# A change to a kernel

A Trainium2 kernel in raw Bass. Each change is traced through the code before it is run; then its result is given, and at the end why.

## The inputs

From the reference program:

~~~python
D_MODEL = 1024
BATCH = 1
SEQ = 256
DEPTH = 2
CHUNK = 64
Q_BLOCK = 128
PLE_DIM = 256
MLA_HEADS = 16
MLA_Q_LORA = D_MODEL // 2
MLA_KV_LORA = D_MODEL // 4
MLA_NOPE = 128
MLA_ROPE = 64
MLA_V = 128
ROPE_THETA = 10000.0
GLA_HEADS = 4
GLA_QK = D_MODEL // 2
GLA_VD = D_MODEL
GLA_DK = GLA_QK // GLA_HEADS
GLA_DV = GLA_VD // GLA_HEADS
GLA_GATE_RANK = 16
GLA_TAU = 16.0
D_FF = 2816
CONV_W = 3
N_MLA = (DEPTH + 1) // 2
N_GLA = DEPTH // 2
DN_ALPHA = (2 * DEPTH) ** 0.25
DN_BETA = (8 * DEPTH) ** -0.25
EPS = 1e-5
NEG_INF = -1e30
N_META = 16
N_A = DEPTH // 2
N_B = DEPTH - N_A
N_HEADS = 8
HEAD_DIM = D_MODEL // N_HEADS
CONV_WIDTH = 3
BLOCK = 128
PAD = (-N_META) % BLOCK
LN_EPS = 1e-5
DEEPNORM_ALPHA = (2 * DEPTH) ** 0.25
DEEPNORM_BETA = (8 * DEPTH) ** -0.25
NEG_INF_2 = -1e30
_drawn_inputs = setup_inputs
def setup_inputs(seed=0):
    out = dict(first_inputs(seed))
    for name, value in second_inputs(seed + 1).items():
        if name != "x":
            out[name + "_2"] = value
    return out
def setup_inputs(seed=0):
    import zlib
    import numpy as np
    out = dict(_drawn_inputs(seed))
    spreads = {}
    factors = {'mla_q_norm': 8.0,
     'mla_kv_norm': 8.0,
     'mla_w_uk': 2.784,
     'gla_b_a': 5.992,
     'gla_o_norm': 33.534,
     'ln1_g': 3.667,
     'ln1_b': 3.928,
     'ln2_g': 3.893,
     'ln2_b': 3.982,
     'ffn_conv_b': 8.0,
     'ple_b_gate': 54.844,
     'f_bias_2': 60.552}
    for name, (base, spread) in spreads.items():
        noise = np.random.default_rng([zlib.crc32(name.encode()), seed]).standard_normal(out[name].shape)
        drawn = base * np.exp(spread * noise) if base else spread * noise
        out[name] = __import__('jax').numpy.asarray(drawn.astype(out[name].dtype))
    for name, factor in factors.items():
        out[name] = (out[name] * factor).astype(out[name].dtype)
    return out
~~~

## The kernel

This version passes the check below. Parts that the changes do not touch are left out, as marked.

~~~python
from contextlib import ExitStack
import numpy as np
import concourse.bass as bass
from concourse import mybir
F32 = mybir.dt.float32
F32R = mybir.dt.float32r
I32 = mybir.dt.int32
ALU = mybir.AluOpType
ACT = mybir.ActivationFunctionType
AX_X = mybir.AxisListType.X
P = 128
D = 1024
KD = D // P
SEQ = 256
META = 16
T = META + SEQ
TOK = slice(META, T)
# ... lines 18 to 21 left out
SLOTS = 7
AHEAD = 4
CHUNK = 64
# ... lines 25 to 33 left out
PHASES = [("mla_in", 7), ("mla_qr", 2), ("mla_qn", 4), ("mla_kn", 2), ("mla_v", 2), ("mla_mid", 10), ("mla_oa", 8), ("mla_ob", 8)]
# ... lines 35 to 49 left out
def mla_source(half, what, i):
    return 7 + 10 * half + MLA_HALF[what] + i
# ... lines 52 to 59 left out
for _i, _s in enumerate(["init", "ln0", "ln1", "ple0", "ln2", "ln3", "ple1", "ln4", "ln5", "ln6", "ln7", "ln8"]):
# ... lines 61 to 73 left out
NPAR = 0
# ... lines 75 to 79 left out
NCON = 0
# ... lines 81 to 83 left out
def token_blocks(cw):
    if cw.start:
        return [(META, P), (META + P, P)]
# ... lines 87 to 93 left out
def ffn_cols(f):
    return slice(0, T) if f in (2, 3) else TOK
def build(nc, stream, xT, metaT, pT, pos, params, consts, causal, wa2, out):
    ctx = ExitStack()
    with ctx:
        def sb(name, shape, dt=F32):
            return ctx.enter_context(nc.sbuf_tensor(name, shape, dt))
        def sem(name):
            return ctx.enter_context(nc.semaphore(name))
        raw_at = -(-nc.sbuf_base // 32) * 32
        raw = sb("raw", [P, SLOTS, UNIT])
        w_hi = sb("w_hi", [P, SLOTS, UNIT], F32R)
        w_lo = nc.alloc_sbuf_tensor_at("w_lo", [P, SLOTS, UNIT], F32R, offset=raw_at)
        x = sb("x", [P, KD, T])
        y = sb("y", [P, KD, T])
        a_hi = sb("a_hi", [P, KD, T], F32R)
        a_lo = sb("a_lo", [P, KD, T], F32R)
# ... lines 111 to 120 left out
        par = sb("par", [P, NPAR])
        con = sb("con", [P, NCON])
# ... lines 123 to 126 left out
        icol = sb("icol", [P, 4], I32)
        ps = ctx.enter_context(nc.psum_tensor("ps", [P, 8, 512], F32))
# ... lines 129 to 135 left out
        ident = con[:, CCOL["ident"]:CCOL["ident"] + P]
        suffix = con[:, CCOL["suffix"]:CCOL["suffix"] + P]
        swap = con[:, CCOL["swap"]:CCOL["swap"] + P]
        chunk_of = con[:, CCOL["chunk_of"]:CCOL["chunk_of"] + 2]
        def pcol(name, i=0):
            return par[:, COL[name] + i:COL[name] + i + 1]
        def ccol(name):
            return con[:, CCOL[name]:CCOL[name] + 1]
# ... lines 144 to 181 left out
        posi = view(tmp, 1664, SEQ).bitcast(I32)
# ... lines 183 to 188 left out
        g_aT = view(tmp, 0, SEQ)
        g_S = view(tmp, 256, 4, 256)
        g_dec = view(tmp, 1280, 4, 4)
        g_bn = view(tmp, 1296, 8, 6)
        g_mv = view(tmp, 1344, 8, 2)
        g_rstd = view(tmp, 1360, 2, 4)
        vT = view(tmp, 0, 2, T)
        mask_a = view(tmp, 544, 416)
        sm_a = view(tmp, 544, 3, 416)
        pt_a = view(tmp, 1792, 2, 384)
        ptm_a = view(tmp, 2560, 2, SEQ)
        row_mean = cols[:, 20:23]
        row_var = cols[:, 24:27]
        row_c = cols[:, 28:32]
        cq_col = view(cols, 44, 2, 8)
        w_landed = [sem(f"w_landed{i}") for i in range(SLOTS)]
        w_hi_ready = sem("w_hi_ready")
        w_lo_ready = sem("w_lo_ready")
        unit_done = sem("unit_done")
        in_x, in_meta, in_pos, in_par, in_con, in_p, in_causal, in_wa2, out_done = (
            sem(n) for n in ("in_x", "in_meta", "in_pos", "in_par", "in_con", "in_p", "in_causal", "in_wa2", "out_done"))
        zeroed = sem("zeroed")
        x_hi_ready = sem("x_hi_ready")
        x_split = sem("x_split")
        meta_split = sem("meta_split")
        h_hi_ready = sem("h_hi_ready")
        h_split = sem("h_split")
        act_step = sem("act_step")
        dve_step = sem("dve_step")
        pool_step = sem("pool_step")
        y_ready = sem("y_ready")
        sq_ready = sem("sq_ready")
        sums_ready = sem("sums_ready")
        stats_ready = sem("stats_ready")
        mean_ready = sem("mean_ready")
        rstd_ready = sem("rstd_ready")
        mean_spread = sem("mean_spread")
        rstd_spread = sem("rstd_spread")
        down_tile = sem("down_tile")
        var_ready = sem("var_ready")
# ... lines 229 to 303 left out
        c_ready = sem("c_ready")
        v_zeroed = sem("v_zeroed")
        q_spread = sem("q_spread")
        mask_ready = sem("mask_ready")
        cq_ready = sem("cq_ready")
        cq_copied = sem("cq_copied")
        aq_copied = sem("aq_copied")
        cols_of = {name: slice(0, T) if name in ("ffn2", "conv", "ffn3") else TOK for name in LN}
        pooled_of = {name: 7 if name.startswith("ffn") else 6 for name in LN}
        def each_unit(phase, body, n=None, first=0):
            n = n or dict(PHASES)[phase]
            base = BASE[phase] + first
            for i in range(n):
                body(base + i, (base + i) % BANKS, i, i // 2, i % BANKS)
        block = ctx.enter_context(nc.Block())
        @block.sync
        def _(sp):
# ... lines 321 to 328 stand in the diff
                load(u)
            for n in range(KD):
                sp.wait_ge(x_ready, 9 * (KD - 1) + n + 1)
                sp.dma_start(out[n * P:(n + 1) * P, :], x[:, n, TOK]).then_inc(out_done, 16)
            sp.wait_ge(out_done, 16 * KD)
        @block.scalar
        def _(act):
            def hi(u):
                if u < UNITS:
                    act.wait_ge(w_landed[u % SLOTS], 16 * (u // SLOTS + 1))
                    nc.scalar.activation(w_hi[:, u % SLOTS, :], raw[:, u % SLOTS, :], ACT.Copy).then_inc(w_hi_ready, 1)
            def hi_next(u):
                hi(u + AHEAD)
            steps = [0]
            def link(ins):
                steps[0] += 1
                ins.then_inc(act_step, 1)
# ... lines 346 to 355 left out
            def warm(func):
                spare(func)
            def layer_norm(k, cw, after=None):
                blocks, rows = len(token_blocks(cw)), token_blocks(cw)[0][1]
                act.wait_ge(var_ready, k + 1)
                nc.scalar.activation(row_var[0:rows, 0:blocks], row_var[0:rows, 0:blocks], ACT.Sqrt).then_inc(std_ready, 1)
                if after is not None:
                    hi_next(after)
                for n in range(KD):
# ... lines 365 to 368 left out
                    if k < 9:
                        nc.scalar.activation(a_hi[:, n, cw], y[:, n, cw], ACT.Identity, scale=pcol("ln_g", KD * k + n),
                                             bias=pcol("ln_b", KD * k + n)).then_inc(x_hi_ready, 1)
            def exponentials(a, w0, w1, sm):
                at = 4 * (a % 2)
                act.wait_ge(maxed, a + 1)
                for b, part in ((0, slice(0, w0)), (1, slice(w0, w0 + w1))):
# ... lines 376 to 378 left out
            def ffn(f):
# ... lines 380 to 382 left out
                def up(u, slot, i, j, r):
                    jb = r // 2
                    if conv:
                        act.wait_ge(unit_done, u + 1)
                        tap, done = ((f_tg, gate_tap), (f_tu, up_tap))[r % 2]
                        nc.scalar.activation(tap[:, jb, 0:n_cols], ps[:, slot, 0:n_cols], ACT.Identity,
                                             scale=par[:, bass.ds(COL["conv_w"] + (3 * f + 2) * 2 * NF + i, 1)],
                                             bias=par[:, bass.ds(COL["conv_b"] + f * 2 * NF + i, 1)]).then_inc(done, 1)
# ... lines 391 to 400 left out
                    if r % 2 == 1:
                        act.wait_ge(h_ready, f * NF + j + 1)
                        nc.scalar.activation(h_hi[:, bass.ds(j, 1), cw], f_h[:, jb:jb + 1, 0:n_cols],
                                             ACT.Copy).then_inc(h_hi_ready, 1)
                def down(u, slot, i, j, r):
                    hi_next(u)
                warm(ACT.Gelu_apprx_tanh if conv else ACT.Silu)
                each_unit(f"up{f}", up)
                warm(ACT.Sqrt)
# ... lines 410 to 413 left out
                each_unit(f"down{f}", down, 10)
                squares(k, range(4), cw)
                hi_next(BASE[f"down{f}"] + 10)
                each_unit(f"down{f}", down, 10, 11)
# ... lines 418 to 426 left out
            def projected(l, i):
                u = BASE[f"proj{l}"] + i
                act.wait_ge(unit_done, u + 1)
                for b in range(2):
                    two = pp[:, 4 * i + 2 * b:4 * i + 2 * b + 2, :].rearrange("p a b -> p (a b)")
                    nc.scalar.activation(two, ps[:, 4 + b, :], ACT.Copy).then_inc(pp_copied, 1)
            def embedding(l):
                warm(ACT.Sigmoid)
                u = BASE[f"gate{l}"]
                for n in range(KD):
# ... lines 437 to 440 left out
                    for m in ([n - 1] if 0 < n < KD - 1 else [n - 1, n] if n else []):
                        act.wait_ge(px_ready, KD * l + m + 1)
                        nc.scalar.activation(b_hi[:, m, TOK], x[:, m, TOK], ACT.Copy).then_inc(x_hi_ready, 1)
                    hi_next(u + n)
            def load_p(l):
                act.dma_start(p_raw, pT[l].rearrange("(k p) t -> p k t", p=P)).then_inc(in_p, 16)
            def split_p(l):
                act.wait_ge(in_p, 16 * (l + 1))
                for n in range(2):
                    nc.scalar.activation(b_hi[:, n, TOK], p_raw[:, n, :], ACT.Copy).then_inc(p_hi, 1)
            def plain(phase, k, cw, per=1):
                early = 3 if per == 1 else 0
                for i in range(early):
                    hi_next(BASE[phase] + i)
                last = dict(PHASES)[phase] - 1
                for i in range(last + 1):
                    if early <= i < last or i == last and per > 1:
                        hi_next(BASE[phase] + i)
                    if i == last - 1 and per == 1:
# ... lines 460 to 480 stand in the diff
                if n < 6:
                    nc.scalar.activation(c_raw[:, n, :], ps[:, (u + n) % BANKS, 0:SEQ], ACT.Copy).then_inc(c_copied, 1)
                    nc.scalar.activation(c_sq[:, n, :], ps[:, (u + n) % BANKS, 0:SEQ], ACT.Square).then_inc(c_copied, 1)
                else:
                    nc.scalar.activation(kr_raw, ps[:, (u + n) % BANKS, 0:SEQ], ACT.Copy).then_inc(c_copied, 1)
                if n < 6:
                    hi_next(u + n)
                if n == 2:
                    act.wait_ge(rope_arg, 1)
                    nc.scalar.activation(sinT, sinT, ACT.Sin).then_inc(rope_tab, 1)
                    nc.scalar.activation(cosT, cosT, ACT.Sin).then_inc(rope_tab, 1)
                    warm(ACT.Sqrt)
            act.wait_ge(c_var, 2)
            nc.scalar.activation(row_c, row_c, ACT.Sqrt).then_inc(c_std, 1)
            for n in range(6):
                act.wait_ge(c_normed, n + 1)
                nc.scalar.activation(b_hi[:, n, TOK], c_raw[:, n, :], ACT.Copy).then_inc(c_hi, 1)
            hi_next(u + 6)
            def two_tiles(dst, i, bank):
                return nc.scalar.activation(dst[:, 2 * i:2 * i + 2, :].rearrange("p a b -> p (a b)"), ps[:, bank, :], ACT.Copy)
# ... lines 501 to 510 left out
            def mla_value(u, i, banks):
                act.wait_ge(unit_done, u + 1)
                for m in range(2):
                    nc.scalar.activation(vm[:, m, 512 * i:512 * i + 512], ps[:, banks[m], :], ACT.Copy).then_inc(v_copied, 1)
            warm(ACT.Exp)
# ... lines 516 to 533 left out
            for i in range(18):
# ... lines 535 to 549 left out
                if i < 16:
# ... lines 551 to 553 left out
                    nc.scalar.activation(pt_m[:, i % 2, :], ps[:, 6, 0:384], ACT.Copy).then_inc(turned_sb, 1)
                if 1 <= i <= 16:
                    act.wait_ge(mixed, i)
                    nc.scalar.activation(h_hi[:, i - 1, TOK], ps[:, 7, 0:SEQ], ACT.Copy).then_inc(h_hi_ready, 1)
            warm(ACT.Sqrt)
# ... lines 559 to 566 left out
            act.dma_start(g_wa2[0:32, :], wa2).then_inc(in_wa2, 16)
# ... lines 568 to 576 left out
            for m in range(2):
                nc.scalar.activation(g_k[:, m, :], ps[:, m, :], ACT.Copy).then_inc(gk_copied, 1)
# ... lines 579 to 588 left out
            for m in range(2):
                nc.scalar.activation(g_v[:, m, 0:512], ps[:, 2 + m, :], ACT.Copy).then_inc(gv_copied, 1)
# ... lines 591 to 599 left out
            for m in range(2):
                nc.scalar.activation(g_v[:, m, 512:1024], ps[:, m, :], ACT.Copy).then_inc(gv_copied, 1)
            for i in range(4):
                u = BASE["gla_q"] + i
                act.wait_ge(unit_done, u + 1)
                nc.scalar.activation(g_q[:, i, :], ps[:, (u + 2) % BANKS, 0:SEQ], ACT.Copy, scale=GLA_SCALE).then_inc(gq_copied, 1)
                hi_next(u)
            def gate_r(n):
                act.wait_ge(unit_done, BASE["gla_r"] + n + 1)
                nc.scalar.activation(g_rs[:, n, :], ps[:, n % 2, 0:SEQ],
                                     ACT.Copy if n in (3, 4) else ACT.Silu).then_inc(gr_ready, 1)
# ... lines 611 to 613 left out
            def gla_high(t):
                act.wait_ge(go_h, t + 1)
                nc.scalar.activation(h_hi[:, t, TOK], g_h[:, t, :], ACT.Copy).then_inc(h_hi_ready, 1)
            for n in range(6):
# ... lines 618 to 621 left out
                if n == 2:
                    warm(ACT.Sqrt)
# ... lines 624 to 637 left out
            warm(ACT.Sqrt)
# ... lines 639 to 647 left out
            layer_norm(LN["ffn2"], slice(0, T))
            for i in range(24):
                u, n = BASE["conv_in"] + i, i // 3
                act.wait_ge(unit_done, u + 1)
                if i % 3 == 0:
                    nc.scalar.activation(f_tg[:, n % 2, :], ps[:, u % BANKS, 0:T], ACT.Copy).then_inc(cg_copied, 1)
                hi_next(u)
                if i % 3 == 2:
                    act.wait_ge(hc_ready, n + 1)
                    nc.scalar.activation(h_hi[:, n, :], f_h[:, n % 2, :], ACT.Copy).then_inc(h_hi_ready, 1)
            plain("conv_out", LN["conv"], slice(0, T))
            layer_norm(LN["conv"], slice(0, T))
            ffn(3)
            layer_norm(LN["ffn3"], slice(0, T))
            for n in range(8):
                u = BASE["kv_k"] + n
                act.wait_ge(unit_done, u + 1)
                nc.scalar.activation(k_sh[:, n, :], ps[:, u % BANKS, 0:T], ACT.Copy).then_inc(ks_copied, 1)
                hi_next(u)
            for n in range(8):
# ... lines 668 to 671 left out
                nc.scalar.activation(vT[:, n % 2, :], ps[:, u % BANKS, 0:T], ACT.Copy).then_inc(vT_copied, 1)
# ... lines 673 to 680 left out
            act.dma_start(mask_a, causal).then_inc(in_causal, 16)
            ffn(4)
            layer_norm(LN["ffn4"], TOK)
            warm(ACT.Exp)
            def query(n):
                u = BASE["att_q"] + n
                act.wait_ge(unit_done, u + 1)
                nc.scalar.activation(a_q[:, n, :], ps[:, ATT_Q_BANK[n], 0:SEQ], ACT.Copy, scale=ATT_SCALE).then_inc(aq_copied, 1)
# ... lines 689 to 691 left out
            for i in range(-2, 9):
# ... lines 693 to 699 left out
                if 0 <= i < 8:
# ... lines 701 to 703 left out
                    nc.scalar.activation(pt_a[:, a % 2, :], ps[:, 6 + a % 2, 0:384], ACT.Copy).then_inc(turned_sb, 1)
                    nc.scalar.activation(ptm_a[:, a % 2, :], ps[:, 2 + a % 2, SEQ:512], ACT.Copy).then_inc(turned_sb, 1)
                if 1 <= i:
                    act.wait_ge(mixed, a)
                    nc.scalar.activation(h_hi[:, i - 1, TOK], ps[:, 2 + (a - 1) % 2, 0:SEQ], ACT.Copy).then_inc(h_hi_ready, 1)
            warm(ACT.Sqrt)
# ... lines 710 to 747 left out
        def _(dve):
            def lo(u):
                if u < UNITS:
                    dve.wait_ge(w_hi_ready, u + 1)
                    nc.vector.tensor_tensor(w_lo[:, u % SLOTS, :], raw[:, u % SLOTS, :], w_hi[:, u % SLOTS, :].bitcast(F32),
                                            ALU.subtract).then_inc(w_lo_ready, 1)
            def lo_next(u):
                lo(u + AHEAD)
# ... lines 756 to 763 left out
            def layer_norm(k, cw, split):
                n_cols = cw.stop - cw.start
                blocks, rows = len(token_blocks(cw)), token_blocks(cw)[0][1]
                mean, spread = row_mean[0:rows, 0:blocks], row_var[0:rows, 0:blocks]
                def summed(bank, base):
                    return ps[0:rows, bank, base:base + blocks * P].rearrange("p (b w) -> p b w", w=P)[:, :, 0]
# ... lines 770 to 796 left out
                for n in range(KD):
                    if k < 9:
                        dve.wait_ge(x_hi_ready, X_SPLIT[split] + n + 1)
                        if n == 0:
                            dve.wait_ge(dve_step, made)
                        nc.vector.tensor_tensor(a_lo[:, n, cw], x[:, n, cw], a_hi[:, n, cw].bitcast(F32),
                                                ALU.subtract).then_inc(x_split, 1)
# ... lines 804 to 837 left out
            def ffn(f):
# ... lines 839 to 842 left out
                def taps(t, jb, slot, i, dve_count):
                    w = COL["conv_w"] + 3 * f * 2 * NF
                    nc.vector.scalar_tensor_tensor(t[:, jb, 1:SEQ], ps[:, slot, 0:SEQ - 1],
                                                   par[:, bass.ds(w + 2 * NF + i, 1)], t[:, jb, 1:SEQ],
                                                   ALU.mult, ALU.add).then_inc(tapped, 1)
                    dve.wait_ge(tapped, dve_count)
                    return nc.vector.scalar_tensor_tensor(t[:, jb, 2:SEQ], ps[:, slot, 0:SEQ - 2],
                                                          par[:, bass.ds(w + i, 1)], t[:, jb, 2:SEQ], ALU.mult, ALU.add)
# ... lines 851 to 877 left out
                if f == 4:
                    dve.wait_ge(in_causal, 16)
# ... lines 880 to 889 left out
                def evict(half, n):
                    if n < 3:
                        dve.wait_ge(down_tile, 6 * f + 3 * half + n + 1)
                    else:
                        dve.wait_ge(unit_done, BASE[f"down{f}"] + 11 * half + 11)
                    residual(LN[f"ffn{f}"], 4 * half + n, 4 * (1 - half) + n, cw)
                each_unit(f"down{f}", down, 10)
# ... lines 897 to 900 left out
                if conv:
                    each_unit(f"down{f}", down, 10, 11)
# ... lines 903 to 907 left out
                else:
                    each_unit(f"down{f}", down, 9, 11)
# ... lines 910 to 919 left out
            def embedding(l):
# ... lines 921 to 923 left out
                for n in range(KD):
# ... lines 925 to 929 left out
                    for m in ([n - 1] if 0 < n < KD - 1 else [n - 1, n] if n else []):
                        dve.wait_ge(x_hi_ready, X_SPLIT[f"ple{l}"] + m + 1)
                        nc.vector.tensor_tensor(b_lo[:, m, TOK], x[:, m, TOK], b_hi[:, m, TOK].bitcast(F32),
                                                ALU.subtract).then_inc(x_split, 1)
                lo_next(u + KD - 1)
            def values(n):
                dve.wait_ge(vt_turned, n + 1)
                dve.wait_ge(v_zeroed, 1)
                nc.vector.tensor_copy(v_sh[0:META, 0, n * P:(n + 1) * P], ps[0:META, 4 + n % 2, 0:P]).then_inc(vs_copied, 1)
# ... lines 939 to 945 left out
            def plain(phase, k, cw, per=1):
                n_units = dict(PHASES)[phase]
                early = 3 if per == 1 else 0
                for i in range(early):
                    lo_next(BASE[phase] + i)
                for i in range(n_units):
                    u = BASE[phase] + i
                    if i % per == per - 1:
                        ahead = i >= 5
                        for back in reversed(range(per)):
                            if ahead:
                                lo_next(u - back)
                        dve.wait_ge(unit_done, u + 1)
                        residual(k, i // per, (u - per + 1) % BANKS, cw)
                        for back in reversed(range(per)):
                            if i - back >= early and not ahead:
                                lo_next(u - back)
# ... lines 963 to 971 stand in the diff
            for u in range(1, AHEAD):
                lo(u)
            u = BASE["mla_in"]
            lo_next(u)
            dve.wait_ge(in_con, 16)
            dve.wait_ge(in_pos, 48)
            link(nc.vector.tensor_copy(posf, posi))
            link(nc.vector.tensor_scalar(cosT, posf, ccol("inv_freq"), None, ALU.mult))
            link(nc.vector.tensor_scalar(rope_a, cosT, float(1 / TWO_PI), MAGIC, ALU.mult, ALU.add))
            link(nc.vector.tensor_scalar(rope_a, rope_a, -MAGIC, None, ALU.add))
            for part in (6.28125, 1.93500518798828125e-3, float(TWO_PI - 6.28125 - 1.93500518798828125e-3)):
                link(nc.vector.scalar_tensor_tensor(cosT, rope_a, -part, cosT, ALU.mult, ALU.add))
            link(nc.vector.tensor_scalar(sinT, cosT, 3.1415925, -3.1415925, ALU.min, ALU.max))
            link(nc.vector.tensor_scalar(rope_b, cosT, float(np.pi / 2), float(TWO_PI), ALU.is_gt, ALU.mult))
            link(nc.vector.scalar_tensor_tensor(cosT, cosT, float(np.pi / 2), rope_b, ALU.add, ALU.subtract))
            nc.vector.tensor_scalar(cosT, cosT, 3.1415925, -3.1415925, ALU.min, ALU.max).then_inc(rope_arg, 1)
            lo_next(u + 1)
            link(nc.vector.tensor_scalar(posi, posi, 6, None, ALU.arith_shift_right))
            link(nc.vector.tensor_scalar(icol[:, 2:4], icol[:, 0:2], 6, None, ALU.arith_shift_right))
            nc.vector.tensor_copy(posf, posi)
            link(nc.vector.tensor_copy(cols[:, 40:42], icol[:, 2:4]))
            nc.vector.tensor_scalar(mask_m[:, 0:P], posf[:, 0:P], cols[:, 40:41], NEG, ALU.is_gt, ALU.mult)
            link(nc.vector.tensor_scalar(mask_m[:, P:384], posf, cols[:, 41:42], NEG, ALU.is_gt, ALU.mult))
            lo_next(u + 2)
            dve.wait_ge(rope_tab, 2)
            link(nc.vector.tensor_scalar(sinT, sinT, ccol("rope_sign"), None, ALU.mult))
            dve.wait_ge(meta_split, 1)
            nc.vector.tensor_tensor(b_lo[:, :, 0:META], x[:, :, 0:META], b_hi[:, :, 0:META].bitcast(F32),
                                    ALU.subtract).then_inc(meta_lo, 1)
            for n in range(3, 6):
                lo_next(u + n)
            dve.wait_ge(c_sums, 1)
            c_summed = ps[:, 6, :].rearrange("p (b w) -> p b w", w=P)[:, :, 0]
            nc.vector.tensor_scalar(row_c[:, 0:2], c_summed[:, 0:2], 1.0 / 512, EPS, ALU.mult, ALU.add).then_inc(c_var, 1)
            nc.vector.tensor_scalar(row_c[:, 2:4], c_summed[:, 2:4], 1.0 / 256, EPS, ALU.mult, ALU.add).then_inc(c_var, 1)
# ... lines 1007 to 1012 stand in the diff
                    nc.vector.scalar_tensor_tensor(c_raw[:, n, :], c_raw[:, n, :], g, ps[:, 6, SEQ * (n // 4):SEQ * (n // 4 + 1)],
                                                   ALU.mult, ALU.mult).then_inc(c_normed, 1)
                if n > 0:
                    dve.wait_ge(c_hi, n)
                    nc.vector.tensor_tensor(b_lo[:, n - 1, TOK], c_raw[:, n - 1, :], b_hi[:, n - 1, TOK].bitcast(F32),
                                            ALU.subtract).then_inc(c_split, 1)
            lo_next(BASE["mla_in"] + 6)
            dve.wait_ge(kr_swapped, 1)
            dve.wait_ge(c_copied, 13)
            dve.wait_ge(c_split, 6)
            nc.vector.tensor_tensor(kr_raw, kr_raw, cosT, ALU.mult)
            link(nc.vector.tensor_tensor(qr_t[:, 0, :], ps[:, 7, 0:SEQ], sinT, ALU.mult))
            dve.wait_ge(zeroed, 3)
            nc.vector.tensor_tensor(krm[0:64, 0, :], kr_raw[0:64, :], qr_t[0:64, 0, :], ALU.add).then_inc(kr_ready, 1)
            nc.vector.tensor_tensor(krm[64:P, 1, :], kr_raw[64:P, :], qr_t[64:P, 0, :], ALU.add).then_inc(kr_ready, 1)
            def rope(half, i, bank):
                dve.wait_ge(qr_swapped, 2 * half + i + 1)
# ... lines 1030 to 1126 left out
            def head_gate(m, t):
                dve.wait_ge(go_turned, m + 1)
                dve.wait_ge(gr_ready, R_SILU[t])
                rows = slice(m * P, (m + 1) * P)
                return nc.vector.scalar_tensor_tensor(g_h[:, t, rows], ps[:, (6, 4)[m] + t // 4, (t % 4) * P:(t % 4 + 1) * P],
                                                      pcol("o_norm", t), g_rs[:, t, rows], ALU.mult, ALU.mult)
# ... lines 1133 to 1175 left out
            layer_norm(LN["ffn2"], slice(0, T), "ln4")
# ... lines 1177 to 1195 left out
            plain("conv_out", LN["conv"], slice(0, T))
            layer_norm(LN["conv"], slice(0, T), "ln5")
            ffn(3)
            layer_norm(LN["ffn3"], slice(0, T), "ln6")
# ... lines 1200 to 1248 left out
        def _(pe):
            def three(dst, wh, wl, xh, xl, first, last):
                nc.tensor.matmul(dst, wh, xh, start=first, stop=False, skip_group_check=True)
                nc.tensor.matmul(dst, wh, xl, start=False, stop=False, skip_group_check=True)
                return nc.tensor.matmul(dst, wl, xh, start=False, stop=last, skip_group_check=True)
            def tile(u, t):
                return w_hi[:, u % SLOTS, t * P:(t + 1) * P], w_lo[:, u % SLOTS, t * P:(t + 1) * P]
            def keep_busy(n, bank=5):
                for _ in range(n):
                    nc.tensor.matmul(ps[:, bank, 0:P], ones[:, :], ones[:, :], start=True, stop=True, skip_group_check=True)
            def whole(cw, src_hi, src_lo, shift=0):
                def body(u, slot, i, j, r):
                    pe.wait_ge(w_lo_ready, u + 1)
                    for k in range(KD):
                        ins = three(ps[:, (slot + shift) % BANKS, 0:cw.stop - cw.start], *tile(u, k), src_hi[:, k, cw], src_lo[:, k, cw],
                                    k == 0, k == KD - 1)
                    ins.then_inc(unit_done, 1)
                return body
            def opening(phase, cw, src_hi, src_lo, split, count, n_units):
                base = BASE[phase]
                pe.wait_ge(w_lo_ready, base + n_units)
# ... lines 1270 to 1276 left out
            def stream_product(phase, cw, src_hi, src_lo, x_stage, n_units=3):
                opening(phase, cw, src_hi, src_lo, x_split, X_SPLIT[x_stage], n_units)
                each_unit(phase, whole(cw, src_hi, src_lo), dict(PHASES)[phase] - n_units, n_units)
            def sums(k, cw, pooled):
                blocks = token_blocks(cw)
                rows = blocks[0][1]
                def column(which, src, first=False, last=False):
                    bank, base = ((6, 0), sum_place(cw))[which]
                    for j, (at, _) in enumerate(blocks):
                        ins = nc.tensor.matmul(ps[0:rows, bank, base + j * P:base + (j + 1) * P], src[:, at:at + rows], ones[:, :],
                                               start=first and j == 0, stop=last, skip_group_check=True)
# ... lines 1288 to 1299 left out
            def spread(k, cw, bank, row, ready, done):
                blocks = token_blocks(cw)
                rows = blocks[0][1]
                pe.wait_ge(ready, k + 1)
                for j, (at, _) in enumerate(blocks):
                    ins = nc.tensor.transpose(ps[:, bank, at - cw.start:at - cw.start + rows],
                                              row[0:rows, j:j + 1].to_broadcast([rows, P]), ident[0:rows, 0:rows])
# ... lines 1307 to 1314 left out
            def spread_c(t):
# ... lines 1316 to 1318 left out
                nc.tensor.matmul(ps[:, 4 + t % 4, 0:T], ident[:, t:t + 1].to_broadcast([P, P]), neg_c,
                                 start=True, stop=True, skip_group_check=True).then_inc(q_spread, 1)
            def turn_c():
                pe.wait_ge(mask_ready, 8)
                for b in range(2):
                    ins = nc.tensor.matmul(ps[:, 4, 8 * b:8 * b + 8], cum_c[0:8, META + b * P:META + (b + 1) * P], ident[0:8, 0:8],
                                           start=True, stop=True, skip_group_check=True)
                ins.then_inc(cq_ready, 1)
            def ffn(f, src_hi, src_lo, x_stage):
# ... lines 1328 to 1330 left out
                opening(f"up{f}", cw, src_hi, src_lo, x_split, X_SPLIT[x_stage], 3)
                for i in range(3, 2 * NF):
                    u = BASE[f"up{f}"] + i
                    whole(cw, src_hi, src_lo)(u, u % BANKS, i, i // 2, i % BANKS)
# ... lines 1335 to 1340 left out
                for half in range(2):
                    bank = 4 * (1 - half)
                    def down(u, slot, i, j, r):
                        pe.wait_ge(w_lo_ready, u + 1)
                        if half == 0:
# ... lines 1346 to 1352 left out
                    u = BASE[f"down{f}"] + 11 * half
                    pe.wait_ge(w_lo_ready, u + 1)
                    pe.wait_ge(h_split, base + (2 if half == 0 else NF))
# ... lines 1356 to 1360 left out
                    closing = (1, 2 if f in CONV_FFNS else 3)[half]
                    each_unit(f"down{f}", down, 10 - closing, 11 * half + 1)
                    u += 11 - closing
                    pe.wait_ge(w_lo_ready, u + closing)
# ... lines 1365 to 1375 left out
            def project(l, i, quarters):
                u = BASE[f"proj{l}"] + i
                pe.wait_ge(w_lo_ready, u + 1)
                pe.wait_ge(p_split, 2 * (l + 1))
                if i:
                    pe.wait_ge(pp_copied, 4 * l + 1 + quarters[0] // 2)
                for q in quarters:
                    dst = ps[:, 4 + q // 2, (q % 2) * SEQ:(q % 2 + 1) * SEQ]
                    for k in range(2):
                        ins = three(dst, *tile(u, 2 * q + k), b_hi[:, k, TOK], b_lo[:, k, TOK], k == 0, k == 1)
                if q == 3:
                    ins.then_inc(unit_done, 1)
            def wide(phase, cw, k, h_count):
                opening(phase, cw, h_hi, h_lo, h_split, h_count - KD, 4)
                for i in range(4, 8):
                    u = BASE[phase] + i
                    pe.wait_ge(y_ready, KD * k + i - 3)
                    whole(cw, h_hi, h_lo)(u, u % BANKS, i, i // 2, i % BANKS)
# ... lines 1394 to 1400 stand in the diff
                    ins = nc.tensor.matmul(ps[:, 6, (at + b) * P:(at + b + 1) * P], acc[:, tokens:tokens + P], ones[:, :],
                                           start=True, stop=True, skip_group_check=True)
            ins.then_inc(c_sums, 1)
            pe.wait_ge(c_copied, 13)
            pe.wait_ge(in_con, 16)
            nc.tensor.matmul(ps[:, 7, 0:SEQ], swap, kr_raw, start=True, stop=True).then_inc(kr_swapped, 1)
            keep_busy(2)
            pe.wait_ge(c_rstd, 1)
            for j in range(4):
                ins = nc.tensor.transpose(ps[:, 6, j * P:(j + 1) * P], row_c[:, j:j + 1].to_broadcast([P, P]), ident)
            ins.then_inc(c_spread, 1)
            keep_busy(6)
            def mla_query(u, bank, fresh=False):
                pe.wait_ge(w_lo_ready, u + 1)
                for q in range(2):
                    for k in range(4):
                        if fresh and q == 0:
# ... lines 1418 to 1421 left out
            def mla_swap(half, i, bank):
                pe.wait_ge(qr_copied, 2 * half + i + 1)
                nc.tensor.matmul(ps[:, bank, :], swap, qr_raw[:, 2 * i:2 * i + 2, :].rearrange("p a b -> p (a b)"),
                                 start=True, stop=True).then_inc(qr_swapped, 1)
            def mla_key(u, banks):
                pe.wait_ge(w_lo_ready, u + 1)
# ... lines 1428 to 1432 left out
            def mla_value(u, banks):
                pe.wait_ge(w_lo_ready, u + 1)
                for m in range(2):
                    tokens = slice(META + m * P, META + (m + 1) * P)
                    for k in range(2):
                        w = slice(512 * k, 512 * k + 512)
                        ins = three(ps[:, banks[m], :], b_hi[:, 4 + k, tokens], b_lo[:, 4 + k, tokens],
                                    w_hi[:, u % SLOTS, w], w_lo[:, u % SLOTS, w], k == 0, k == 1)
                ins.then_inc(unit_done, 1)
            def mla_scores(t):
# ... lines 1443 to 1445 left out
                for b, at, width in ((0, 0, P), (1, P, SEQ)):
                    block_q = slice(b * P, (b + 1) * P)
                    dst = ps[:, 4 + t % 2, at:at + width]
                    nc.tensor.matmul(dst, qn[:, slot, block_q], kn[:, slot, 0:width], start=True, stop=False,
                                     skip_group_check=True)
                    ins = nc.tensor.matmul(dst, qr[:, slot // 2, block_q], krm[:, t % 2, 0:width], start=False, stop=True,
                                           skip_group_check=True)
# ... lines 1453 to 1463 left out
            def mla_mix(t):
# ... lines 1465 to 1467 left out
                v = slice((t % 8) * P, (t % 8 + 1) * P)
                nc.tensor.matmul(ps[:, 7, 0:SEQ], vm[:, 0, v], pt_m[:, t % 2, 0:SEQ], start=True, stop=False,
                                 skip_group_check=True)
                nc.tensor.matmul(ps[:, 7, P:SEQ], vm[:, 1, v], pt_m[:, t % 2, SEQ:384], start=False, stop=True,
                                 skip_group_check=True).then_inc(mixed, 1)
            def mla_out(u, part, bank):
                pe.wait_ge(w_lo_ready, u + 1)
# ... lines 1475 to 1583 left out
            ffn(0, a_hi, a_lo, "ln0")
# ... lines 1585 to 1590 left out
            stream_product("gate0", TOK, a_hi, a_lo, "ln1")
            pe.wait_ge(pp_copied, 4)
            opening("gla_a", TOK, b_hi, b_lo, x_split, X_SPLIT["ple0"], 1)
            def by_token(phase, i, first_bank):
                u = BASE[phase] + i
                slot = u % BANKS
                pe.wait_ge(w_lo_ready, u + 1)
                for kk in range(2):
                    k = 2 * (i % 4) + kk
                    for m in range(2):
                        tokens = slice(META + m * P, META + (m + 1) * P)
                        w = slice(512 * kk, 512 * kk + 512)
                        ins = three(ps[:, first_bank + m, :], b_hi[:, k, tokens], b_lo[:, k, tokens],
                                    w_hi[:, u % SLOTS, w], w_lo[:, u % SLOTS, w], k == 0, k == KD - 1)
# ... lines 1605 to 1608 left out
            pe.wait_ge(in_wa2, 16)
# ... lines 1610 to 1618 left out
            for m in range(2):
                for hd in range(4):
                    ins = nc.tensor.matmul(ps[:, 4, hd * 4 + 2 * m:hd * 4 + 2 * m + 2], g_la[:, m, hd * P:(hd + 1) * P],
                                           chunk_of, start=True, stop=True, skip_group_check=True)
# ... lines 1623 to 1626 left out
            def update(c):
                m, rows = c // 2, slice(CHUNK * (c % 2), CHUNK * (c % 2 + 1))
                if c > 0:
                    pe.wait_ge(state_ready, c)
                for hd in range(4):
                    ins = nc.tensor.matmul(ps[:, 4 + hd // 2, (hd % 2) * 256:(hd % 2 + 1) * 256],
                                           g_k[rows, m, hd * P:(hd + 1) * P], g_v[rows, m, hd * 256:(hd + 1) * 256],
                                           start=True, stop=True, skip_group_check=True)
                ins.then_inc(upd_ready, 1)
            def read_state(c):
                m, rows = c // 2, slice(CHUNK * (c % 2), CHUNK * (c % 2 + 1))
                pe.wait_ge(state_ready, c + 1)
                for hd in range(4):
                    ins = nc.tensor.matmul(ps[rows, (6, 2)[m] + hd // 2, (hd % 2) * 256:(hd % 2 + 1) * 256],
                                           g_q[:, hd, CHUNK * c:CHUNK * (c + 1)], g_S[:, hd, :],
                                           start=True, stop=True, skip_group_check=True)
# ... lines 1643 to 1651 left out
            def gate_r(n):
# ... lines 1653 to 1655 left out
                whole(TOK, b_hi, b_lo)(u, n % 2, n, 0, 0)
            pe.wait_ge(gv_copied, 2)
            for i in range(4):
# ... lines 1659 to 1664 left out
                whole(TOK, b_hi, b_lo, 2)(u, u % BANKS, i, i // 2, i)
# ... lines 1666 to 1679 left out
            ffn(1, a_hi, a_lo, "ln2")
# ... lines 1681 to 1686 left out
            stream_product("gate1", TOK, a_hi, a_lo, "ln3")
            pe.wait_ge(meta_lo, 1)
            ffn(2, b_hi, b_lo, "ple1")
            stats(LN["ffn2"], slice(0, T), 7)
            stream_product("conv_in", slice(0, T), a_hi, a_lo, "ln4")
            keep_busy(9)
            wide("conv_out", slice(0, T), LN["conv"], H_SPLIT["ffn3"])
            ffn(3, a_hi, a_lo, "ln5")
            stats(LN["ffn3"], slice(0, T), 7)
            stream_product("kv_k", slice(0, T), a_hi, a_lo, "ln6")
            def turn_values(n):
# ... lines 1698 to 1700 left out
                for at, first, rows in ((0, 0, META), (P, META, P), (2 * P, META + P, P)):
                    ins = nc.tensor.transpose(ps[0:rows, 4 + n % 2, at:at + P], vT[:, n % 2, first:first + rows], ident)
                ins.then_inc(vt_turned, 1)
            for n in range(8):
                u = BASE["kv_v"] + n
                whole(slice(0, T), a_hi, a_lo)(u, u % BANKS, n, n // 2, n % BANKS)
# ... lines 1707 to 1709 left out
            whole(slice(0, T), a_hi, a_lo)(u, u % BANKS, 0, 0, 0)
            turn_values(7)
            pe.wait_ge(vs_copied, 16)
            ffn(4, a_hi, a_lo, "ln6")
            stats(LN["ffn4"], TOK, 7)
            u_q, u_o = BASE["att_q"], BASE["att_o"]
            pe.wait_ge(w_lo_ready, u_q + 3)
            for k in range(KD):
                pe.wait_ge(x_split, X_SPLIT["ln7"] + k + 1)
                for n in range(3):
                    ins = three(ps[:, ATT_Q_BANK[n], 0:SEQ], *tile(u_q + n, k), a_hi[:, k, TOK], a_lo[:, k, TOK], k == 0, k == KD - 1)
                    if k == KD - 1:
                        ins.then_inc(unit_done, 1)
            def att_query(n):
                pe.wait_ge(w_lo_ready, u_q + n + 1)
                pe.wait_ge(aq_copied, {3: 1, 4: 2, 5: 4, 6: 5, 7: 6}[n])
                for k in range(KD):
                    ins = three(ps[:, ATT_Q_BANK[n], 0:SEQ], *tile(u_q + n, k), a_hi[:, k, TOK], a_lo[:, k, TOK], k == 0, k == KD - 1)
                ins.then_inc(unit_done, 1)
            def att_scores(t):
# ... lines 1730 to 1733 left out
                for b, at, width in ((0, 0, META + P), (1, META + P, T)):
                    ins = nc.tensor.matmul(ps[:, 4 + a % 2, at:at + width], a_q[:, t, b * P:(b + 1) * P], k_sh[:, t, 0:width],
                                           start=True, stop=True, skip_group_check=True)
                ins.then_inc(scores, 1)
            def att_turn(t):
# ... lines 1739 to 1746 left out
                for at, src in ((0, p0[:, META:META + P]), (P, p1[:, META:META + P]), (2 * P, p1[:, META + P:T])):
# ... lines 1748 to 1751 left out
            def att_mix(t):
                a = 16 + t
                v = slice(t * P, (t + 1) * P)
                pe.wait_ge(turned_sb, 16 + 2 * (t + 1))
                nc.tensor.matmul(ps[:, 2 + a % 2, 0:SEQ], v_sh[:, 1, v], pt_a[:, a % 2, 0:SEQ], start=True, stop=False,
                                 skip_group_check=True)
                nc.tensor.matmul(ps[:, 2 + a % 2, P:SEQ], v_sh[:, 2, v], pt_a[:, a % 2, SEQ:384], start=False, stop=False,
                                 skip_group_check=True)
                nc.tensor.matmul(ps[:, 2 + a % 2, 0:SEQ], v_sh[:, 0, v], ptm_a[:, a % 2, :], start=False, stop=True,
                                 skip_group_check=True).then_inc(mixed, 1)
            def att_out(t):
                if t == 0:
                    pe.wait_ge(w_lo_ready, u_o + 4)
# ... lines 1765 to 1786 left out
            for n in range(4, 8):
                pe.wait_ge(w_lo_ready, u_o + n + 1)
# ... lines 1789 to 1792 left out
            ffn(5, a_hi, a_lo, "ln8")
# ... lines 1794 to 1804 left out
def _mla_units(i):
# ... lines 1806 to 1810 left out
    for half in (slice(0, 8), slice(8, 16)):
        wide = slice(half.start * P, half.stop * P)
        yield _units(_tiles(uq[:, half, :P].reshape(512, 1024)))
        yield _units(_tiles(uq[:, half, P:].reshape(512, 512)))
# ... lines 1815 to 1869 left out
def _constants():
# ... lines 1871 to 1883 left out
    first = np.where(np.arange(META + P)[None, :] <= META + q, 0.0, NEG)
    second = np.where(np.arange(T)[None, :] <= META + P + q, 0.0, NEG)
    return c, np.concatenate([first, second], axis=1).astype(np.float32)
def kernel(**inputs):
# ... lines 1888 to 1890 left out
    consts, causal = _constants()
# ... lines 1892 to 1894 left out
    arrays = {
        "stream": np.concatenate(list(_stream(i)), axis=0),
        "xT": i["x"][0].T,
        "metaT": i["meta_2"].T,
        "pT": i["p"][:, 0].transpose(0, 2, 1),
        "pos": i["positions"],
        "params": _params(i),
        "consts": consts,
# ... lines 1903 to 1912 left out
~~~

## The check

Each version is built for the chip and then run in the instruction-level simulator with its race detector on. The run must end, and the outputs must be finite and agree with the reference within bounds. A version can fail by a data race, a semaphore race, a deadlock, NaN or inf, wrong values, a read of memory that it has not written, or a refusal by the build. The simulator fills memory that was never written with NaN and refuses most reads of bytes that still belong to an earlier tile.

## Change 1, to the kernel above

~~~diff
--- before.py
+++ after.py
@@ -321,8 +321,23 @@
             def load(u):
                 sp.dma_start(raw[:, u % SLOTS, :], stream[SOURCE[u]:SOURCE[u] + 1, :, :].rearrange("a p n -> p (a n)")
                              ).then_inc(w_landed[u % SLOTS], 16)
-            sp.dma_start(x[:, :, TOK], xT.rearrange("(k p) t -> p k t", p=P)).then_inc(in_x, 16)
-            for u in range(SLOTS):
+            def load_x(half):
+                k = slice(4 * half, 4 * half + 4)
+                rows = slice(4 * half * P, (4 * half + 4) * P)
+                sp.dma_start(x[:, k, TOK], xT[rows, :].rearrange("(k p) t -> p k t", p=P)).then_inc(in_x, 16)
+            load_x(0)
+            load(0)
+            load_x(1)
+            load(1)
+            load(2)
+            sp.dma_start(posi, pos.partition_broadcast(P).rearrange("q a t -> q (a t)")).then_inc(in_pos, 16)
+            sp.dma_start(con[:, :], consts).then_inc(in_con, 16)
+            load(3)
+            for b in range(2):
+                sp.dma_start(icol[:, b:b + 1], pos[0, b * P:(b + 1) * P].rearrange("(p a) -> p a", a=1)).then_inc(in_pos, 16)
+            sp.dma_start(x[:, :, 0:META], metaT.rearrange("(k p) t -> p k t", p=P)).then_inc(in_meta, 16)
+            sp.dma_start(par[:, :], params).then_inc(in_par, 16)
+            for u in range(4, SLOTS):
                 load(u)
             for u in range(SLOTS, UNITS):
                 sp.wait_ge(unit_done, u - SLOTS + 1)
@@ -460,21 +475,20 @@
                         hi_next(BASE[phase] + last)
                     if i % per == per - 1:
                         squares(k, [i // per], cw)
-            act.dma_start(par[:, :], params).then_inc(in_par, 16)
-            act.dma_start(con[:, :], consts).then_inc(in_con, 16)
-            act.dma_start(x[:, :, 0:META], metaT.rearrange("(k p) t -> p k t", p=P)).then_inc(in_meta, 16)
-            act.dma_start(posi, pos.partition_broadcast(P).rearrange("q a t -> q (a t)")).then_inc(in_pos, 16)
-            for b in range(2):
-                act.dma_start(icol[:, b:b + 1], pos[0, b * P:(b + 1) * P].rearrange("(p a) -> p a", a=1)).then_inc(in_pos, 16)
+            act.wait_ge(zeroed, 2)
+            warm(ACT.Copy)
+            act.wait_ge(in_x, 16)
+            for n in range(4):
+                nc.scalar.activation(a_hi[:, n, TOK], x[:, n, TOK], ACT.Copy).then_inc(x_hi_ready, 1)
             hi(0)
-            act.wait_ge(in_x, 16)
-            for n in range(KD):
+            act.wait_ge(in_x, 32)
+            for n in range(4, KD):
                 nc.scalar.activation(a_hi[:, n, TOK], x[:, n, TOK], ACT.Copy).then_inc(x_hi_ready, 1)
             for u in range(1, AHEAD):
                 hi(u)
             act.wait_ge(in_meta, 16)
             nc.scalar.activation(b_hi[:, :, 0:META], x[:, :, 0:META], ACT.Copy).then_inc(meta_split, 1)
-            act.wait_ge(zeroed, 2)
+            act.wait_ge(in_par, 16)
             u = BASE["mla_in"]
             for n in range(7):
                 act.wait_ge(unit_done, u + n + 1)
@@ -963,9 +977,9 @@
             nc.vector.memset(ones[:, :], 1.0).then_inc(zeroed, 1)
             nc.vector.memset(ones1[:, :], 1.0).then_inc(zeroed, 1)
             nc.vector.memset(krm.rearrange("p a b -> p (a b)"), 0.0).then_inc(zeroed, 1)
-            lo(0)
-            dve.wait_ge(in_x, 16)
             for n in range(KD):
+                if n == 4:
+                    lo(0)
                 dve.wait_ge(x_hi_ready, n + 1)
                 nc.vector.tensor_tensor(a_lo[:, n, TOK], x[:, n, TOK], a_hi[:, n, TOK].bitcast(F32),
                                         ALU.subtract).then_inc(x_split, 1)
@@ -1007,6 +1021,7 @@
             dve.wait_ge(c_std, 1)
             nc.vector.reciprocal(row_c, row_c).then_inc(c_rstd, 1)
             dve.wait_ge(c_spread, 1)
+            dve.wait_ge(in_par, 16)
             for n in range(7):
                 if n < 6:
                     g = pcol("q_norm", n) if n < 4 else pcol("kv_norm", n - 4)
@@ -1394,7 +1409,19 @@
                 stats(k, cw, 6)
             pe.wait_ge(zeroed, 1)
             keep_busy(20)
-            stream_product("mla_in", TOK, a_hi, a_lo, "init", 1)
+            pe.wait_ge(w_hi_ready, 1)
+            for k in range(KD):
+                pe.wait_ge(x_hi_ready, k + 1)
+                nc.tensor.matmul(ps[:, 0, 0:SEQ], tile(0, k)[0], a_hi[:, k, TOK], start=k == 0, stop=False, skip_group_check=True)
+            for k in range(KD):
+                pe.wait_ge(x_split, k + 1)
+                nc.tensor.matmul(ps[:, 0, 0:SEQ], tile(0, k)[0], a_lo[:, k, TOK], start=False, stop=False, skip_group_check=True)
+            pe.wait_ge(w_lo_ready, 1)
+            for k in range(KD):
+                ins = nc.tensor.matmul(ps[:, 0, 0:SEQ], tile(0, k)[1], a_hi[:, k, TOK], start=False, stop=k == KD - 1,
+                                       skip_group_check=True)
+            ins.then_inc(unit_done, 1)
+            each_unit("mla_in", whole(TOK, a_hi, a_lo), 6, 1)
             for at, acc in ((0, acc1), (2, acc2)):
                 pe.wait_ge(c_pooled, at // 2 + 1)
                 for b, (tokens, _) in enumerate(token_blocks(TOK)):
~~~

### Trace

1. Hunks in order.
- Sync queue: the one `x` load becomes `load_x(0)` and `load_x(1)`, covering k 0..3 and k 4..7, each adding 16 to `in_x`. Weight loads 0..3 are interleaved with them. `posi`, `con`, two `icol` columns, the META columns of `x`, and `par` move here, on `in_pos`, `in_con`, `in_meta`, `in_par`.
- Scalar: those DMA starts go. `zeroed` >= 2 and `warm(ACT.Copy)` come first, then `in_x` >= 16, four `a_hi` copies, `hi(0)`, `in_x` >= 32, four more copies. `in_par` >= 16 is added before the `mla_in` loop.
- Vector start: `in_x` is no longer waited on, and `lo(0)` moves between n = 3 and n = 4.
- Vector norm: `in_par` >= 16 is added before `pcol` is used.
- Tensor: unit 0 of `mla_in` is written out into bank 0 in three passes, with waits on `w_hi_ready`, `x_hi_ready`, `x_split` and `w_lo_ready`. Units 1..6 go through `each_unit`.

2. Load shapes. Half 0 has `k = slice(0, 4)` and rows 0..511. Half 1 has `slice(4, 8)` and rows 512..1023. `xT[rows, :].rearrange("(k p) t -> p k t", p=P)` is [128, 4, 256], as is `x[:, k, TOK]`, with TOK = 16..271. The SBUF side steps partitions in dim 0 only. The halves are disjoint and together fill the old region. The META load writes columns 0..15, which neither half touches. Shapes close.

3. Which increments can bring `in_x` to 16? The Sync queue issues `load_x(0)`, `load(0)`, `load_x(1)` with no `wait_ge` between them, and `.then_inc(in_x, 16)` stands on both x loads. Both can therefore be in flight together on one semaphore.

The Trainium skill's page on DMA says that a DMA's 16 is made of +1 writes from up to 16 engines that finish independently. It also says that two DMAs in flight sharing one semaphore can fill each other's count.

With 128 partitions, k is 16 for each. Suppose engines 0..14 have finished half 0 and engine 15 lags. The count is 15. Engine 0 finishes half 1, and the count is 16. `act.wait_ge(in_x, 16)` then passes.

The next instruction reads `x[:, n, TOK]` for n = 0..3 on all 128 partitions, but engine 15's partitions (92..95 and 124..127 in the 128-partition swizzle) have not landed.

4. Could queue order rescue it? Both loads are issued by `sp`, but the same page states that completion is not FIFO per issuing engine and that nothing orders DMAs across the 16 engines. `load(0)` standing between them adds transfer time, not an order. No printed line makes the second load wait for the first: the first wait in the Sync program that the diff shows is `sp.wait_ge(unit_done, u - SLOTS + 1)`, after all these loads. So 16 does not identify half 0. This is followed to a failure: the wait can be met by different increments.

5. The second wait, `act.wait_ge(in_x, 32)`. Two loads add 32 in total and nothing else printed adds to `in_x`, so 32 means both have landed. Only the 16 is ambiguous.

6. Other grouped semaphores. `in_pos` receives three DMAs, 48 in total, and the printed Vector wait is `dve.wait_ge(in_pos, 48)`, which is the full total. `in_con`, `in_meta` and `in_par` have one DMA each and waits of 16. `w_landed` is one per slot; loads 0..6 use slots 0..6 once, and a slot is reused only after `unit_done`. These close.

7. Vector loses its `in_x` wait. For n = 0 it waits `x_hi_ready` >= 1, which Scalar raises after reading `x` behind its own `in_x` wait. The path is transitive, so n = 4..7 are sound behind 32. For n = 0..3 it inherits the fault of step 3: `x` is read for the subtract as well.

8. Deadlock? Scalar makes four copies without needing Vector beyond `zeroed` >= 2, which Vector's first memsets supply. Scalar then runs `hi(0)` on `w_landed[0]` = 16. Vector does n = 0..3, then `lo(0)` waits `w_hi_ready` >= 1, supplied by `hi(0)`, then n = 4..7. Scalar's n = 4..7 need only `in_x` = 32. Tensor needs `w_hi_ready` 1, `x_hi_ready` 1..8, `x_split` 1..8 and `w_lo_ready` 1, all supplied. No cycle.

9. `lo(0)` writes `w_lo` over `raw`, since `w_lo` is placed at `raw_at`. It reads `raw[:, 0, :]` in the same instruction, after `hi(0)` finished its read by way of `w_hi_ready`. Scalar does not read slot 0 again before the next load. The order closes as before.

10. Tensor's unit 0. The first pass has start at k = 0 and adds k = 1..7 of hi × hi. The second adds hi × lo, k = 0..7. The third adds lo × hi, with stop at k = 7. That is 24 products, the same set that `three` makes over eight k. Only k = 0 of pass one clears the written bits of bank 0; `keep_busy(20)` uses bank 5. `tile(0, k)[0]` is `w_hi` columns 128k to 128k+127, ready at `w_hi_ready` 1; `tile(0, k)[1]` waits for `w_lo_ready` 1. One `unit_done` increment is made. Then `each_unit(..., 6, 1)` runs units 1..6, each waiting `w_lo_ready` u + 1. Seven units in all, matching `("mla_in", 7)`. Closes.

11. Parameter and constant reads. Vector uses `pcol` behind `in_par` >= 16 and `ccol` behind `in_con` >= 16. Tensor waits `in_con` before `swap`; `ident` in the transposes comes after that same wait. Scalar waits `in_par` before its `mla_in` loop. The body of `spare`, which `warm` calls, is left out, so its operands are not judged; `zeroed` >= 2 now precedes it.

12. Weighing. The one printed fault is the wait for 16 on `in_x` while two DMAs carry that semaphore. It is met at Scalar's first real copy, before anything else in the change matters. It is a property of the program's ordering, so a race detector can report it whether or not stale bytes appear in that run. The unordered read of `x` is its consequence; the primary fault is a wait that different increments can meet. The rest of the change closes. The forecast is a semaphore race on `in_x`, with a data race on `x` as the nearest alternative.

Verdict before the run: it fails with a semaphore race (chance of passing: 13 in 100).

### Result

The version failed with a semaphore race.

~~~text
SemaphoreRace: Activation (I-1191) waits for semaphore $110 in_x >= 16, which can be met by SP (I-54) (incremented it to 16) and also by SP (I-56) (incremented it to 32): on hardware the wait may pass after either.
~~~

## Trying a fix

Step 3 found this: Activation I-1191 is `act.wait_ge(in_x, 16)`; SP I-54 is `load_x(0)` and I-56 `load_x(1)`, both counting on $110 `in_x`. Each half needs its own semaphore, which keeps the loads overlapped. Step 6 clears the other grouped waits.

~~~diff
--- before.py
+++ after.py
@@ -208,4 +208,5 @@
         in_x, in_meta, in_pos, in_par, in_con, in_p, in_causal, in_wa2, out_done = (
             sem(n) for n in ("in_x", "in_meta", "in_pos", "in_par", "in_con", "in_p", "in_causal", "in_wa2", "out_done"))
+        in_x_late = sem("in_x_late")
         zeroed = sem("zeroed")
         x_hi_ready = sem("x_hi_ready")
@@ -325,5 +326,5 @@
                 k = slice(4 * half, 4 * half + 4)
                 rows = slice(4 * half * P, (4 * half + 4) * P)
-                sp.dma_start(x[:, k, TOK], xT[rows, :].rearrange("(k p) t -> p k t", p=P)).then_inc(in_x, 16)
+                sp.dma_start(x[:, k, TOK], xT[rows, :].rearrange("(k p) t -> p k t", p=P)).then_inc((in_x, in_x_late)[half], 16)
             load_x(0)
             load(0)
@@ -482,5 +483,5 @@
                 nc.scalar.activation(a_hi[:, n, TOK], x[:, n, TOK], ACT.Copy).then_inc(x_hi_ready, 1)
             hi(0)
-            act.wait_ge(in_x, 32)
+            act.wait_ge(in_x_late, 16)
             for n in range(4, KD):
                 nc.scalar.activation(a_hi[:, n, TOK], x[:, n, TOK], ACT.Copy).then_inc(x_hi_ready, 1)
~~~

Only `load_x(0)` now raises `in_x` and only `load_x(1)` raises `in_x_late`, so each wait for 16 names one DMA. Scalar meets both waits before the copies that read each half, and Vector follows through `x_hi_ready`. The patch costs one semaphore. The remaining risk is a left-out reader that takes `in_x` >= 16 for all of `x`, or one of `par` or `con` that the moved loads no longer order. A pass is likely. Chance of passing: 85 in 100.

The patched version passed the check.

The pass confirms that one semaphore per half removes the race and that the left-out readers need no other order in the simulator; the patched version was not run on a chip. The patch cures the fault and keeps the split and its overlap. "Each half needs its own semaphore" is too strong: a Sync wait between the loads would also do, without the overlap. Step 6 does not name `in_p`, whose `16 * (l + 1)` is a partial count at l = 0; the change leaves it as it was, and the calls of `load_p` and `split_p` that would order it are not printed.

## Why change 1 failed

An increment that a wait does not count is safe when it is ordered after that wait or after the increments that the wait counts; the second load's increments were ordered after neither. The ground is the Trainium skill's DMA page, cited in step 3. A chip could then copy bytes of `x` that have not landed; not run. Before the change one load carried the semaphore, and each printed wait for 16 was for the whole total.

The trace in hindsight. The forecast of the trace was right, and by the reported cause. Step 3 decided it, with step 4 ruling out queue order as a rescue; step 5 rightly kept 32 apart as the full total. Step 11 left the body of `spare` unjudged because it is not printed. The patched version keeps the other hunks of the change, so its pass agrees, for the simulator, with steps 6 to 11: the split unit 0, the moved `lo(0)` and the moved loads pass there together, though no run tested one of them alone.

To carry over. When several DMAs count on one semaphore, check each wait for less than the total: it is safe only if every increment that it does not count is ordered after the wait or after the increments that it counts. Otherwise the count does not say which transfer landed: wait for the total, let the issuer wait for the earlier transfer before it starts the next, or give each transfer its own semaphore.
